# A change to a kernel

A Trainium2 kernel in raw Bass. Each change is traced through the code before it is run; then its result is given, and at the end why.

## The inputs

From the reference program:

~~~python
D_MODEL = 1024
BATCH = 1
SEQ = 1024
DEPTH = 2
GRID_W = 64
CTX_LEN = 256
RMS_EPS = 1e-6
DN_HEADS = 4
DN_DK = 128
DN_DV = 128
DN_CHUNK = 64
QKV_CONV = 3
SC_WIDTH = 512
SC_CONV = 3
DN_QK_W = DN_HEADS * DN_DK
DN_V_W = DN_HEADS * DN_DV
QKV_W = 2 * DN_QK_W + DN_V_W
C_GATE = QKV_W
C_ALPHA = C_GATE + DN_V_W
C_BETA = C_ALPHA + 2 * DN_HEADS
C_SC = C_BETA + 2 * DN_HEADS
IN0_COLS = C_SC + 3 * SC_WIDTH
MIX0_WIDTH = DN_V_W + SC_WIDTH
ATT_HEADS = 16
ATT_KV_HEADS = 4
GQA_GROUP = ATT_HEADS // ATT_KV_HEADS
ATT_HD = 64
WINDOW = 128
Q_BLOCK = 128
ROPE_BASE = 10000.0
IN1_COLS = (ATT_HEADS + 2 * ATT_KV_HEADS) * ATT_HD
MIX1_WIDTH = ATT_HEADS * ATT_HD
N_GROUPS = 4
EXPERTS_PER_GROUP = 8
N_EXPERTS = N_GROUPS * EXPERTS_PER_GROUP
TOP_K = 2
D_EXPERT = 512
MOE_BLOCK = 128
N_EVEN = (DEPTH + 1) // 2
N_ODD = DEPTH // 2
kernel_name = 'hybrid_deltanet_shortconv_swa_hmoe_prefix_dit'
F32 = jnp.float32
_drawn_inputs = setup_inputs
def setup_inputs(seed: int = 0) -> dict:
    key = jax.random.key(seed)
    ks = jax.random.split(key, 24)
    D = D_MODEL
    def nrm(k, shape, fan):
        return jax.random.normal(k, shape, F32) * (fan ** -0.5)
    def std(k, shape):
        return jax.random.normal(k, shape, F32)
    dt = jnp.exp(jax.random.uniform(ks[13], (N_EVEN, 2, DN_HEADS), F32,
                                    minval=math.log(1e-3), maxval=math.log(1e-1)))
    return {
        'x': std(ks[0], (BATCH, SEQ, D)),
        'c': std(ks[1], (BATCH, D)),
        'ctx': std(ks[2], (BATCH, CTX_LEN, D)),
        'c_ctx': std(ks[3], (D,)),
        'ada_w': nrm(ks[4], (DEPTH, D, 6 * D), D),
        'ada_b': 0.02 * std(ks[5], (DEPTH, 6 * D)),
        'norm_mix': 1.0 + 0.1 * std(ks[6], (DEPTH, D)),
        'norm_ffn': 1.0 + 0.1 * std(ks[7], (DEPTH, D)),
        'norm_final': 1.0 + 0.1 * std(ks[8], (D,)),
        'ab_w_in': nrm(ks[9], (N_EVEN, D, IN0_COLS), D),
        'ab_conv_qkv': nrm(ks[10], (N_EVEN, QKV_CONV, QKV_W), QKV_CONV),
        'ab_conv_sc': nrm(ks[11], (N_EVEN, SC_CONV, SC_WIDTH), SC_CONV),
        'ab_a_log': jnp.log(jax.random.uniform(ks[12], (N_EVEN, 2, DN_HEADS), F32, minval=1.0, maxval=16.0)),
        'ab_dt_bias': dt + jnp.log(-jnp.expm1(-dt)),
        'ab_out_norm': 1.0 + 0.1 * std(ks[14], (N_EVEN, DN_DV)),
        'ab_w_out': nrm(ks[15], (N_EVEN, MIX0_WIDTH, D), MIX0_WIDTH),
        'at_w_in': nrm(ks[16], (N_ODD, D, IN1_COLS), D),
        'at_sink': 0.5 * std(ks[17], (N_ODD, ATT_HEADS)),
        'at_w_out': nrm(ks[18], (N_ODD, MIX1_WIDTH, D), MIX1_WIDTH),
        'moe_w_group': nrm(ks[19], (DEPTH, D, N_GROUPS), D),
        'moe_w_expert': nrm(ks[20], (DEPTH, D, N_EXPERTS), D),
        'moe_w1': nrm(ks[21], (DEPTH, N_EXPERTS, D, D_EXPERT), D),
        'moe_w3': nrm(ks[22], (DEPTH, N_EXPERTS, D, D_EXPERT), D),
        'moe_w2': nrm(ks[23], (DEPTH, N_EXPERTS, D_EXPERT, D), D_EXPERT),
    }
def setup_inputs(seed=0):
    import zlib
    import numpy as np
    out = dict(_drawn_inputs(seed))
    spreads = {}
    factors = {'at_sink': 8.0}
    for name, (base, spread) in spreads.items():
        noise = np.random.default_rng([zlib.crc32(name.encode()), seed]).standard_normal(out[name].shape)
        drawn = base * np.exp(spread * noise) if base else spread * noise
        out[name] = jnp.asarray(drawn.astype(out[name].dtype))
    for name, factor in factors.items():
        out[name] = (out[name] * factor).astype(out[name].dtype)
    return out
~~~

## The kernel

This version passes the check below. Parts that the changes do not touch are left out, as marked.

~~~python
from contextlib import ExitStack, contextmanager
import numpy as np
import concourse.bass as bass
import concourse.mybir as mybir
F32 = mybir.dt.float32
I32 = mybir.dt.int32
U32 = mybir.dt.uint32
ACT = mybir.ActivationFunctionType
ALU = mybir.AluOpType
AX = mybir.AxisListType
P = 128
D = 1024
KC = D // P
SEQ, CTX = 1024, 256
# ... lines 15 to 19 left out
NH = 4
W0 = NH * P
ATT_H, ATT_KV, HD = 16, 4, 64
# ... lines 23 to 30 left out
UNIT = P // 2
# ... lines 32 to 35 left out
def primed(n):
    return n + PRIME
# ... lines 38 to 41 left out
    def __init__(self, eng, sem, per=0):
        self.eng, self.sem, self.per, self.base, self.n = eng, sem, per, 0, 0
# ... lines 44 to 64 left out
    def sb(self, name, shape, dt=F32):
        self.ids += 1
        return self.scopes[-1].enter_context(self.nc.sbuf_tensor(f"{name}_{self.ids}", list(shape), dt))
    def sem(self, name, start=PRIME):
        self.ids += 1
        sem = self.nc.alloc_semaphore(f"{name}_{self.ids}")
        self.sems[-1].append(sem)
        if start:
            self.unprimed.append(sem)
        return sem
    def block(self):
        for sem in self.unprimed:
# ... lines 77 to 90 left out
def ds(i, n):
    return bass.ds(i, n)
def modulation(k, l, block=None, banks_free=None):
# ... lines 94 to 119 left out
    if l == 0:
        @block.gpsimd
        def _(pool):
            pool.dma_start(k.eye[:], dr["const_eye"]).then_inc(h_in, 16)
# ... lines 124 to 130 left out
    def _(pe):
        pe.wait_ge(c_silu, 1)
        for g in range(GR):
# ... lines 134 to 137 left out
            for j in range(KC):
                pe.wait_ge(w_in[j], (g + 1) * 16)
                for q in RQ:
                    mm = pe.matmul(bank(g, q)[32 * q:32 * q + 2, :], sc[:, j, :],
                                   w[:, j, q * NW:(q + 1) * NW], start=(j == 0), stop=(j == KC - 1))
                mm.then_inc(piece_used, 1)
# ... lines 144 to 174 left out
def spread_row(k, eng, dst, l, v, m, done):
    row = k.dram["mods"][l, v:v + 1, m * D:(m + 1) * D]
    eng.dma_start(dst, row.to_broadcast([P, D])).then_inc(done, 16)
def norm_mod(k, l, which, first, aT=None, logits=None, early=None):
# ... lines 179 to 181 left out
    S = k.sb("shift_rows", [P, 2, D])
# ... lines 183 to 191 left out
    NL = GROUPS + NE
# ... lines 193 to 203 left out
    def _(sp):
# ... lines 205 to 209 left out
        if moe:
# ... lines 211 to 214 left out
            def body(i, n, v):
                for u in range(2):
                    sp.wait_ge(a_ready, primed(2 * n + u + 1))
                    sp.dma_start(dr["moe_x"][ds(i * 2 * P + u * P, P), :], a[u][:]).then_inc(a_stored[u], 16)
# ... lines 219 to 222 left out
    def _(act):
# ... lines 224 to 229 left out
        def body(i, n, v):
            for u in range(2):
# ... lines 232 to 234 left out
                for half in range(2):
# ... lines 236 to 240 left out
                    nc.scalar.copy(dst, src).then_inc(aT_ready, 1)
# ... lines 242 to 277 left out
    def _(pe):
# ... lines 279 to 281 left out
        def body(i, n, v):
# ... lines 283 to 289 left out
            if moe:
                pe.wait_ge(logits_taken, primed(2 * n))
                for u in range(2):
                    pe.wait_ge(aT_ready, primed(4 * n + 2 * u + 2))
                    for c in range(KC):
                        mm = pe.matmul(k.bank[4 + u][:, 0:NL], fT[:, u, c, :], wr[:, c, :],
                                       start=(c == 0), stop=(c == KC - 1))
                    mm.then_inc(logits_ready, 1)
        passes(pe, body)
def project0(k, aT):
# ... lines 300 to 312 left out
    ones, zero = k.sb("ones", [P, P]), k.sb("zero", [P, D])
# ... lines 314 to 318 left out
    consts_in, ones_set, pads_set = k.sem("consts_in"), k.sem("ones_set"), k.sem("pads_set")
# ... lines 320 to 336 left out
    def _(sp):
# ... lines 338 to 347 left out
        with sp.Fori(1, NH) as h:
            for j in range(PARTS):
                sp.wait_ge(z_ready[j % 2], primed((h - 1) * CNT[j % 2] + use(j) + 1))
                sp.dma_start(w[j][:], src[:, :, ds(h * P + COLS[j], P)]).then_inc(w_in[j], 16)
    def store_channels(eng, part, h):
# ... lines 353 to 355 left out
        eng.dma_start(out[CT:NT, :, ds(h * P, P)].rearrange("t p n -> p t n"),
                      z[:, LAT0:LAT0 + SEQ].rearrange("p (t n) -> p t n", n=P)).then_inc(y_stored, 16)
    @block.gpsimd
    def _(pool):
        nc.gpsimd.memset(ones[:], 1.0).then_inc(ones_set, 1)
# ... lines 361 to 363 left out
        pool.dma_start(more, zero[:].unsqueeze(1).to_broadcast([P, MAXP - 2 * NT, D])).then_inc(cleared, 16)
        with pool.Fori(0, NH) as h:
# ... lines 366 to 368 left out
            for n, part in enumerate((2, 3)):
                pool.wait_ge(turn_taken, primed(h * 6 + 3 * n + 3))
                pool.dma_start(dr["heads"][part, :, :, ds(h * P, P)].rearrange("t p n -> p t n"),
# ... lines 372 to 378 left out
    def _(pe):
        pe.wait_ge(wab_in, primed(16))
        pe.wait_ge(ones_set, primed(1))
        for t in range(NT):
            for j in range(KC):
                mm = pe.matmul(k.bank[7][:, t * 4 * NH:(t + 1) * 4 * NH], aT[:, j, t * P:(t + 1) * P], wab[:, j, :],
                               start=(j == 0), stop=(j == KC - 1))
        mm.then_inc(ab_ready, 1)
        pe.wait_ge(ab_taken, primed(1))
        def part(h, j):
# ... lines 389 to 392 left out
            for n, (at, width) in enumerate(SPANS):
                for c in range(KC):
                    mm = pe.matmul(k.bank[3 * s + n][:, 0:width], w[j][:, c, :], aT[:, c, at:at + width],
                                   start=(c == 0), stop=(c == KC - 1))
            mm.then_inc(z_ready[s], 1)
# ... lines 398 to 401 left out
        def norms(h, n):
            pe.wait_ge(sq_ready, primed(h * 2 + n + 1))
            for s, (at, width) in enumerate(SPANS):
                at += 2 if s else 0
                pe.matmul(aux(h, 3 * n + s)[:, 0:width], ones[:], y[:, at:at + width],
                          start=True, stop=True).then_inc(norm_ready, 1)
        def turns(h, n):
# ... lines 409 to 412 left out
            for g in range(3):
                to = aux(h, 6 + 3 * n + g)
                for q in range(min(4, NT - 4 * g)):
                    t = 4 * g + q
                    at = t * P + (2 if t >= CT else 0)
                    mm = pe.transpose(to[:, q * P:(q + 1) * P], z[:, at:at + P], k.eye[:])
                mm.then_inc(norm_ready, 1)
# ... lines 420 to 432 left out
    def _(act):
        act.wait_ge(ab_ready, primed(1))
        nc.scalar.copy(k.ab[:].rearrange("p t n -> p (t n)"), k.bank[7][:, 0:NT * 4 * NH]).then_inc(ab_taken, 1)
        act.wait_ge(pads_set, primed(1))
        def raw(h, j, dst):
            s = j % 2
            act.wait_ge(z_ready[s], primed(h * CNT[s] + use(j) + 1))
            for n, (at, width) in enumerate(SPANS):
                at += 3 if n else 1
                c = nc.scalar.copy(dst[:, at:at + width], k.bank[3 * s + n][:, 0:width])
# ... lines 443 to 453 left out
        def take_turns(h, n):
            act.wait_ge(bt_free, primed(h * 2 + n))
            for g in range(3):
                act.wait_ge(norm_ready, primed(h * AUX + 6 + 3 * n + g + 1))
                tiles = min(4, NT - 4 * g)
                nc.scalar.copy(bt[:, 4 * g:4 * g + tiles, :].rearrange("p t n -> p (t n)"),
                               k.bank[6 + g % 2 if n == 0 else 7 - g % 2][:, 0:tiles * P]).then_inc(turn_taken, 1)
        with act.Fori(0, NH) as h:
# ... lines 462 to 472 left out
            for m, (at, width) in enumerate(SPANS):
                c = nc.scalar.activation(k.gate[:, ds(h, 1), at:at + width].rearrange("p a n -> p (a n)"),
# ... lines 475 to 482 left out
    def _(dve):
# ... lines 484 to 489 left out
        def conv(h, taps, col):
            c = taps[:, :, ds(h + col, 1)].rearrange("p t a -> p (t a)")
# ... lines 492 to 510 left out
        with dve.Fori(0, NH) as h:
# ... lines 512 to 532 left out
            for n, (at, width) in enumerate(SPANS):
                c = nc.vector.tensor_tensor(k.short[:, ds(h, 1), at:at + width].rearrange("p a n -> p (a n)"),
# ... lines 535 to 538 left out
def delta_scan(k, oT):
    nc, dr = k.nc, k.dram
    R2 = range(2)
    merge = k.sb("merge", [P, 2, LEVELS, P])
    ones = k.sb("ones", [P, P])
# ... lines 544 to 552 left out
    KT, QT, K, V = per_step("KT"), per_step("QT"), per_step("K"), per_dir("V")
# ... lines 554 to 557 left out
    VB, R, VN, VD, S = per_dir("V_beta"), per_dir("R"), per_dir("v_new"), per_dir("v_decayed"), per_dir("S")
    consts_in, ones_set, state_set, stats = k.sem("consts_in"), k.sem("ones_set"), k.sem("state_set"), k.sem("stats")
# ... lines 560 to 564 left out
    g_rows, kk_ready, a_turned, p_ready, dt_ready = (sems(n) for n in ("g_rows", "kk_ready", "a_turned", "p_ready", "dt_ready"))
    ks_ready, vn_ready, o_ready, ds_ready = (sems(n) for n in ("ks_ready", "vn_ready", "o_ready", "ds_ready"))
    e_ready, at_ready, kq_ready, t_ready, pm_ready = (sems(n) for n in ("e_ready", "at_ready", "kq_ready", "t_ready", "pm_ready"))
    tt_ready, r_ready, vd_ready, o_added, s_ready = (sems(n) for n in ("tt_ready", "r_ready", "vd_ready", "o_added", "s_ready"))
# ... lines 569 to 572 left out
    bank = [[k.bank[4 * d + n][:].rearrange("p (h n) -> p h n", h=NH) for n in range(4)] for d in R2]
# ... lines 574 to 583 left out
    def stat(x, t, d):
        return (x[:, ds(t, 1), NH * d:NH * d + NH].rearrange("p a h -> p (a h)").unsqueeze(2)
                .to_broadcast([P, NH, P]))
    def all_heads(x):
        return x.unsqueeze(1).to_broadcast([P, NH, P])
# ... lines 589 to 591 left out
    def _(sp):
        sp.dma_start(merge[:], dr["const_merge"].rearrange("d l p n -> p d l n")).then_inc(consts_in, 16)
        sp.dma_start(alog[:], dr["ab_a_log"].rearrange("a d h -> a (d h)").to_broadcast([P, 2 * NH])).then_inc(consts_in, 16)
        sp.dma_start(dtb[:], dr["ab_dt_bias"].rearrange("a d h -> a (d h)").to_broadcast([P, 2 * NH])).then_inc(consts_in, 16)
        def body(s, i, u, tiles):
            for d in R2:
# ... lines 598 to 600 left out
                for part, dst in enumerate((QT, KT, K)):
                    sp.dma_start(dst[d][u][:].rearrange("p h n -> p (h n)"),
                                 dr["heads"][part, ds(tiles[d], 1)].rearrange("a p n -> p (a n)")).then_inc(tile_in[d][u], 16)
            for d in R2:
                sp.wait_ge(vb_ready[d], primed(s))
                sp.dma_start(V[d][:].rearrange("p h n -> p (h n)"),
                             dr["heads"][3, ds(tiles[d], 1)].rearrange("a p n -> p (a n)")).then_inc(v_in[d], 16)
        passes(sp, body)
    @block.gpsimd
    def _(pool):
        nc.gpsimd.memset(ones[:], 1.0).then_inc(ones_set, 1)
# ... lines 612 to 615 left out
        def body(s, i, u, tiles):
            for d in R2:
                pool.wait_ge(g_rows[d], primed(s))
                nc.gpsimd.tensor_tensor(GU[d][:], all_heads(k.tri[:, d, :]), stat(la, tiles[d], d), ALU.mult).then_inc(rows_in[d], 1)
                nc.gpsimd.tensor_tensor(BI[d][:], all_heads(k.eye[:]), stat(beta, tiles[d], d), ALU.mult).then_inc(rows_in[d], 1)
# ... lines 621 to 624 left out
            for d in R2:
# ... lines 626 to 629 left out
                nc.gpsimd.tensor_tensor(TT[d][:], all_heads(k.eye[:]), TT[d][:], ALU.subtract).then_inc(tt0_ready[d], 1)
            for d in R2:
# ... lines 632 to 634 left out
                pool.wait_ge(r_ready[d], primed(s))
                pool.wait_ge(o_ready[d], primed(s))
                nc.gpsimd.tensor_tensor(QTd[d][:], QT[d][u][:], EG[d][:], ALU.mult).then_inc(qtd_ready[d], 1)
                nc.gpsimd.tensor_tensor(VB[d][:], V[d][:], stat(beta, tiles[d], d), ALU.mult).then_inc(vb_ready[d], 1)
            for d in R2:
                pool.wait_ge(o_ready[d], primed(s + 1))
# ... lines 641 to 643 left out
    def _(act):
# ... lines 645 to 657 left out
        def body(s, i, u, tiles):
# ... lines 659 to 665 left out
            for d in R2:
                act.wait_ge(vn_ready[d], primed(s + 1))
                act.wait_ge(o_ready[d], primed(s))
                nc.scalar.copy(VN[d][:], bank[d][1]).then_inc(vn_copied[d], 1)
        passes(act, body)
    @block.vector
    def _(dve):
        dve.wait_ge(consts_in, primed(48))
        prep = Steps(dve, prep_order)
        bias = dtb[:].unsqueeze(1).to_broadcast(ST)
# ... lines 676 to 679 left out
        prep.link(nc.vector.scalar_tensor_tensor(out=la[:], in0=la[:], scalar=-1.0,
                                                 in1=alog[:].unsqueeze(1).to_broadcast(ST), op0=ALU.mult, op1=ALU.mult))
# ... lines 682 to 694 left out
        def body(s, i, u, tiles):
# ... lines 696 to 709 left out
            for d in R2:
                dve.wait_ge(a_turned[d], primed(s + 1))
                st.link(nc.vector.tensor_tensor(T[d][:], bank[d][0], all_heads(merge[:, d, 0, :]), ALU.mult))
                nc.vector.tensor_tensor(T[d][:], all_heads(k.eye[:]), T[d][:], ALU.subtract).then_inc(t_ready[d], 1)
            for n in range(MERGES):
                for d in R2:
                    dve.wait_ge(p_ready[d], primed(s * MERGES + n + 1))
# ... lines 717 to 730 left out
            for d in R2:
# ... lines 732 to 734 left out
                nc.vector.tensor_tensor(R[d][:], VB[d][:], R[d][:], ALU.subtract).then_inc(r_ready[d], 1)
# ... lines 736 to 738 left out
            for d in R2:
                o = oT[:, :, ds(tiles[d] * P, P)]
                dve.wait_ge(o_ready[d], primed(s + 1))
# ... lines 742 to 749 left out
    def _(pe):
        pe.wait_ge(ones_set, primed(1))
# ... lines 752 to 754 left out
        pe.matmul(flat[0][2][:, 0:2 * NT * NH], ones[:], la[:].rearrange("p t h -> p (t h)"),
# ... lines 756 to 758 left out
        def heads(to, lhs, rhs, start=True, stop=True):
            for h in range(NH):
                mm = pe.matmul(to[:, h, :], lhs[:, h, :], rhs[:, h, :], start=start, stop=stop)
            return mm
        def body(s, i, u, tiles):
            for d in R2:
                pe.wait_ge(rows_in[d], primed(2 * s + 2))
                pe.wait_ge(r_ready[d], primed(s))
                pe.wait_ge(vd_ready[d], primed(s))
                pe.wait_ge(vn_copied[d], primed(s))
                pe.matmul(flat[d][0][:], ones[:], GU[d][:].rearrange("p h n -> p (h n)"), start=True, stop=True)
                pe.matmul(flat[d][1][:], ones[:], BI[d][:].rearrange("p h n -> p (h n)"), start=True,
# ... lines 771 to 777 left out
            for d in R2:
                pe.wait_ge(at_ready[d], primed(s + 1))
                pe.wait_ge(eg_ready[d], primed(s + 1))
                for h in range(NH):
                    mm = pe.transpose(bank[d][0][:, h, :], AT[d][:, h, :], k.eye[:])
                mm.then_inc(a_turned[d], 1)
            for n in range(MERGES):
                for d in R2:
# ... lines 786 to 789 left out
                    heads(bank[d][1], AT[d], T[d]).then_inc(p_ready[d], 1)
# ... lines 791 to 801 left out
            for d in R2:
                pe.wait_ge(r_ready[d], primed(s + 1))
                pe.wait_ge(tt_ready[d], primed((s + 1) * MERGES))
                heads(bank[d][1], TT[d], R[d]).then_inc(vn_ready[d], 1)
            for d in R2:
                pe.wait_ge(vn_copied[d], primed(s + 1))
                pe.wait_ge(qtd_ready[d], primed(s + 1))
                for h in range(NH):
                    pe.matmul(bank[d][2][:, h, :], S[d][:, h, :], QTd[d][:, h, :], start=True, stop=False)
                    mm = pe.matmul(bank[d][2][:, h, :], VN[d][:, h, :], KQ[d][:, h, :], start=False, stop=True)
                mm.then_inc(o_ready[d], 1)
# ... lines 813 to 816 left out
def gate_heads(k, oT, early):
    nc, dr = k.nc, k.dram
    ones, wn = k.sb("ones", [P, P]), k.sb("out_norm", [P, 1])
    sq, r = k.sb("squares", [P, 3, 512]), k.sb("rstd", [P, 3, 512])
    w_in, ones_set, sq_ready, sum_ready = k.sem("w_in"), k.sem("ones_set"), k.sem("sq_ready"), k.sem("sum_ready")
# ... lines 822 to 824 left out
    def span(x, h, at, width):
        return x[:, ds(h, 1), at:at + width].rearrange("p a n -> p (a n)")
# ... lines 827 to 831 left out
    def _(pool):
        nc.gpsimd.memset(ones[:], 1.0).then_inc(ones_set, 1)
# ... lines 834 to 848 left out
    def _(pe):
        pe.wait_ge(ones_set, primed(1))
        with pe.Fori(0, NH) as h:
            for n, (at, width) in enumerate(SPANS):
                pe.wait_ge(sq_ready, primed(h * 3 + n + 1))
                pe.wait_ge(mean_ready, primed(h * 3))
                pe.matmul(k.bank[n][:, 0:width], ones[:], sq[:, n, 0:width], start=True, stop=True).then_inc(sum_ready, 1)
# ... lines 856 to 873 left out
def project_out(k, l, first, lhs, weights):
# ... lines 875 to 885 left out
    def _(pe):
        pe.wait_ge(w_in, primed(weights.all_in))
        for n, t in enumerate(tiles):
            if n >= 2:
                pe.wait_ge(y_scaled, primed(2 * n - 2))
            for half in range(2):
                for c in range(KC):
                    mm = pe.matmul(k.bank[2 * (n % 2) + half][:], lhs(c, t), w[:, c, half * 512:(half + 1) * 512],
                                   start=(c == 0), stop=(c == KC - 1))
                mm.then_inc(y_ready, 1)
# ... lines 896 to 919 left out
def route(k, first, logits, slots, wts, table):
# ... lines 921 to 924 left out
    ones, strict = k.sb("ones", [P, P]), k.sb("strict", [P, P])
# ... lines 926 to 952 left out
    def _(sp):
        sp.dma_start(ramp[:], dr["const_ramp"].to_broadcast([P, P])).then_inc(c_in, 16)
    @block.gpsimd
    def _(pool):
        nc.gpsimd.memset(ones[:], 1.0).then_inc(consts, 1)
        nc.gpsimd.tensor_tensor(strict[:], k.tri[:, 0, :], k.eye[:], ALU.subtract).then_inc(consts, 1)
# ... lines 959 to 976 left out
    def _(pe):
# ... lines 978 to 981 left out
        pe.matmul(k.bank[1][:, 0:T * NE], ones[:], flat, start=True, stop=True).then_inc(counted, 1)
    @block.vector
    def _(dve):
        V = nc.vector
        st = Steps(dve, order)
        G, E = logits[:, :, 0:GROUPS], logits[:, :, GROUPS:].rearrange("p t (g e) -> p t g e", g=GROUPS)
        def cols(x, n):
            return x.unsqueeze(2).to_broadcast([P, T, n])
        def rows(x, n):
            return x[:, 0:n].unsqueeze(1).to_broadcast([P, T, n])
# ... lines 992 to 1002 left out
        st.link(V.tensor_tensor(big[:], E, gh[:].unsqueeze(3).to_broadcast([P, T, GROUPS, PER]), ALU.mult))
# ... lines 1004 to 1012 left out
        for c in range(2):
            st.link(V.tensor_tensor(hot[:, c].rearrange("p t (g e) -> p t g e", g=GROUPS),
                                    gh[:].unsqueeze(3).to_broadcast([P, T, GROUPS, PER]),
                                    eh[:, c].unsqueeze(2).to_broadcast([P, T, GROUPS, PER]), ALU.mult))
# ... lines 1017 to 1031 left out
        st.link(V.tensor_tensor(over[:], run[:].unsqueeze(2).to_broadcast([P, NE, MOST]),
                                thresholds[:].unsqueeze(1).to_broadcast([P, NE, MOST]), ALU.is_gt))
        st.link(V.tensor_reduce(units[:], over[:], AX.X, ALU.add))
        st.link(V.tensor_tensor_scan(incl[:], ones[:, 0:NE], units[:], 0.0, ALU.mult, ALU.add))
        st.link(V.tensor_tensor(excl[:], incl[:], units[:], ALU.subtract))
        st.link(V.tensor_scalar(excl[:], excl[:], float(UNIT), None, ALU.mult))
        st.link(V.tensor_tensor(pos[:], pos[:], excl[:].unsqueeze(1).to_broadcast([P, T, NE]), ALU.add))
# ... lines 1039 to 1044 left out
        st.link(V.tensor_tensor_scan(rank_upto[:], ones[:, 0:NE], active[:], 0.0, ALU.mult, ALU.add))
        st.link(V.tensor_tensor(rank[:], rank_upto[:], active[:], ALU.subtract))
        R = slice(0, NE)
        by_rank = ramp[:, R].unsqueeze(2).to_broadcast([P, NE, NE])
        st.link(V.tensor_tensor(cmp[:, R], rank_upto[:].unsqueeze(1).to_broadcast([P, NE, NE]), by_rank, ALU.is_le))
# ... lines 1050 to 1052 left out
        st.link(V.tensor_tensor(cmp[:, R], rank[:].unsqueeze(1).to_broadcast([P, NE, NE]), by_rank, ALU.is_le))
        st.link(V.tensor_tensor(cmp[:, R], cmp[:, R], units[:].unsqueeze(1).to_broadcast([P, NE, NE]), ALU.mult))
        st.link(V.tensor_reduce(last_unit[:], cmp[:, R], AX.X, ALU.add))
        st.link(V.tensor_scalar(thresholds2[:], ramp[:, 0:MAXP], 2.0, None, ALU.mult))
        st.link(V.tensor_tensor(blocks_of[:], last_unit[:].unsqueeze(2).to_broadcast([P, NE, MAXP]),
                                thresholds2[:].unsqueeze(1).to_broadcast([P, NE, MAXP]), ALU.is_gt))
# ... lines 1059 to 1064 left out
        st.link(V.tensor_tensor(cmp[:], far[:].unsqueeze(1).to_broadcast([P, U, NE]),
                                ramp[:, 0:U].unsqueeze(2).to_broadcast([P, U, NE]), ALU.is_le))
# ... lines 1067 to 1071 left out
        for r in range(RING):
            if r:
                st.link(V.tensor_scalar(triple[:], triple[:], 1.0, None, ALU.add))
            st.link(V.tensor_tensor(cmp[:, :, 0:NR], owner[:].unsqueeze(2).to_broadcast([P, U, NR]),
                                    triple[:].unsqueeze(1).to_broadcast([P, U, NR]), ALU.is_ge))
            st.link(V.tensor_reduce(rounds[:, r], cmp[:, :, 0:NR], AX.X, ALU.add))
        per = tf[:, Table.OF_BLOCK:].rearrange("p (b n) -> p b n", n=Table.PER)
        st.link(V.scalar_tensor_tensor(out=owner[:], in0=rounds[:, 0], scalar=-float(RING), in1=owner[:], op0=ALU.mult, op1=ALU.add))
# ... lines 1080 to 1083 left out
        st.link(V.tensor_tensor(cmp[:, 0:B], tf[:, Table.BLOCKS_UPTO:Table.BLOCKS_UPTO + NE].unsqueeze(1).to_broadcast([P, B, NE]),
                                ramp[:, 0:B].unsqueeze(2).to_broadcast([P, B, NE]), ALU.is_le))
# ... lines 1086 to 1090 left out
        for u in range(2):
# ... lines 1092 to 1094 left out
            st.link(V.tensor_tensor(cmp[:, 0:B, 0:NR], nxt[:].unsqueeze(2).to_broadcast([P, B, NR]),
                                    triple[:].unsqueeze(1).to_broadcast([P, B, NR]), ALU.is_ge))
# ... lines 1097 to 1102 left out
def experts(k, l, first, table):
    nc, dr = k.nc, k.dram
    R2, RR = range(2), range(RING)
# ... lines 1106 to 1128 left out
    def _(sp):
        def entry(base, m, lo, hi):
            return sp.value_load(table[0:1, ds(m + base, 1)], min_val=lo, max_val=hi)
        def load13(m, r, wait=True):
            e = entry(Table.EXPERT, m, 0, NE - 1)
            used = entry(Table.BLOCKS_UPTO, m - RING, 1, MAXP) if wait else None
            for half, name in enumerate(("moe_w1", "moe_w3")):
                if wait:
                    sp.wait_ge((xw1_ready, up_ready)[half], primed(used))
                sp.dma_start(w13[:, r, half, :], dr[name][l, ds(e, 1)].rearrange("a (p j) n -> p (a j n)", p=P)).then_inc(w13_in[r], 16)
        active = sp.value_load(table[0:1, Table.ACTIVE:Table.ACTIVE + 1], min_val=1, max_val=NE)
        sp.wait_ge(idx_in, 16)
        load13(0, 0, wait=False)
# ... lines 1142 to 1150 left out
    def _(pool):
# ... lines 1152 to 1154 left out
        def gather(j):
            if not isinstance(j, int) or j:
                pool.wait_ge(x_in, j * 16)
            nc.gpsimd.tensor_copy(one[:], idx[:, ds(j, 1)]).then_inc(idx_ready, 1)
# ... lines 1159 to 1167 left out
    X, UP, HT, Y = (0, 1), (2, 3), 4, (5, 6)
    @block.tensor
    def _(pe):
        def entry(j, n, hi):
            return pe.value_load(table[0:1, ds(j * Table.PER + (Table.OF_BLOCK + n), 1)], min_val=0, max_val=hi)
# ... lines 1173 to 1176 left out
        def turn_x(j):
# ... lines 1178 to 1181 left out
            for c in range(KC):
                t = pe.transpose(k.bank[X[c // 4]][:, (c % 4) * P:(c % 4 + 1) * P], x[:, c:D:KC], k.eye[:])
            t.then_inc(x_turned, 1)
        def turn_h(j):
            pe.wait_ge(h_ready, primed(j + 1))
            for c in range(FC):
                t = pe.transpose(k.bank[HT][:, c * P:(c + 1) * P], h[:, c:FF:FC], k.eye[:])
# ... lines 1189 to 1191 left out
        def up(j, buf, loads):
# ... lines 1193 to 1196 left out
            def products(r):
                for half in R2:
                    for c in range(KC):
                        for u in R2:
                            mm = pe.matmul(k.bank[UP[half]][u * UNIT:(u + 1) * UNIT, :], xT[:, c, u * UNIT:(u + 1) * UNIT],
                                           w13[:, r if u else ds(buf[0], 1), half, c * FF:(c + 1) * FF].rearrange(
                                               "p n -> p n" if u else "p a n -> p (a n)"),
                                           start=(c == 0), stop=(c == KC - 1))
                    mm.then_inc((xw1_ready, up_ready)[half], 1)
            by_buffer(buf[1], products)
        def down(j):
# ... lines 1208 to 1213 left out
            def products(r):
                for half in R2:
                    for c in range(FC):
                        for u in R2:
                            at = c * D + half * 512
                            mm = pe.matmul(k.bank[Y[half]][u * UNIT:(u + 1) * UNIT, :], hT[:, c, u * UNIT:(u + 1) * UNIT],
                                           w2[:, r if u else ds(buf[0], 1), at:at + 512].rearrange(
                                               "p n -> p n" if u else "p a n -> p (a n)"),
                                           start=(c == 0), stop=(c == FC - 1))
                    mm.then_inc((y0_mm, y_mm)[half], 1)
# ... lines 1224 to 1239 left out
    def _(act):
# ... lines 1241 to 1246 left out
        def turned(j):
# ... lines 1248 to 1250 left out
            nc.scalar.copy(*copy_xT(0)).then_inc(xT_act, 1)
        def second(j):
            act.wait_ge(y_mm, primed(j + 1))
            act.wait_ge(y_stored, primed(j * 16))
            nc.scalar.copy(y[:, 512:], k.bank[Y[1]][:]).then_inc(y_act, 1)
            act.wait_ge(y_act, primed(j + 1))
            act.wait_ge(y_dve, primed(j + 1))
            act.dma_start(dr["moe_y"][ds(j * P, P), :], y[:]).then_inc(y_stored, 16)
        def value(column, lo, hi):
            return act.value_load(table[0:1, ds(column, 1)], min_val=lo, max_val=hi)
        def load2(rank, r):
            e = value(rank + Table.EXPERT, 0, NE - 1)
            act.dma_start(w2[:, r, :], dr["moe_w2"][l, ds(e, 1)].rearrange("a (p j) n -> p (a j n)", p=P)).then_inc(w2_in[r], 16)
# ... lines 1264 to 1316 left out
def combine(k, l, first, slots, wts, final=False):
    nc, dr, H = k.nc, k.dram, k.H
    R2 = range(2)
# ... lines 1320 to 1331 left out
    def _(sp):
        for v in R2:
            spread_row(k, sp, g[:, v, :], l, v, 5, g_in)
        if final:
            sp.dma_start(w[:], dr["norm_final"].rearrange("(a n) -> a n", a=1).to_broadcast([P, D])).then_inc(w_in, 16)
# ... lines 1337 to 1407 left out
def project1(k, aT, weights):
    nc, dr = k.nc, k.dram
    R2 = range(2)
    QW, KW = ATT_H * HD, ATT_KV * HD
    RH = (QW + KW) // HD
    NF = HD // 4
# ... lines 1414 to 1416 left out
    kd = [k.sb(f"k_twice{s}", [P, ATT_KV, 2, HD]) for s in R2]
# ... lines 1418 to 1450 left out
    def _(pe):
        pe.wait_ge(w_in, primed(weights.all_in))
        def project(t):
# ... lines 1454 to 1456 left out
            for g in ((2,) if t < CT else (0, 1, 2)):
                for c in range(KC):
                    mm = pe.matmul(k.bank[3 * s + g][:], aT[:, c, t * P:(t + 1) * P], w[:, c, g * 512:(g + 1) * 512],
                                   start=(c == 0), stop=(c == KC - 1))
            mm.then_inc(z_ready, 1)
        def turn(t):
            s = t % 2
            pe.wait_ge(kd_ready, primed(t + 1))
            for g in ((2,) if t < CT else (0, 1, 2)):
# ... lines 1466 to 1468 left out
                for q in range(4):
# ... lines 1470 to 1472 left out
                    mm = pe.transpose(k.bank[6 + r % 2][:, q * P:(q + 1) * P], src, k.eye[:])
                mm.then_inc(turned, 1)
# ... lines 1475 to 1480 left out
    def _(act):
        for t in range(NT + 1):
            if t < NT:
# ... lines 1484 to 1487 left out
                for g in ((2,) if t < CT else (0, 1, 2)):
                    c = nc.scalar.copy(z[s][:, g * 512:(g + 1) * 512], k.bank[3 * s + g][:])
# ... lines 1490 to 1499 left out
                nc.scalar.copy(kd[s][:], keys.unsqueeze(2).to_broadcast([P, ATT_KV, 2, HD])).then_inc(kd_ready, 1)
            if t > 0:
                u = t - 1
                for g in ((2,) if u < CT else (0, 1, 2)):
                    r = rounds(u) + (g if u >= CT else 0)
                    act.wait_ge(turned, primed(r + 1))
                    nc.scalar.copy(out[u % 2][:, 4 * g:4 * g + 4, :].rearrange("p c n -> p (c n)"),
                                   k.bank[6 + r % 2][:]).then_inc(taken, 1)
    def halves(t):
        s = t % 2
        u = z[s][:, 0:QW + KW].rearrange("p (h a b f) -> p h a b f", a=2, b=2, f=NF)
        cos, sin = (rope[:, t - CT, n].unsqueeze(1).to_broadcast([P, RH, 2, NF]) for n in R2)
# ... lines 1512 to 1535 left out
def attend(k, att, early):
    nc, dr = k.nc, k.dram
    R2 = range(2)
    W, C = 3 * P, CTX
    PAIRS, KVS = ATT_H // 2, ATT_KV
    M, KM = 2 * PAIRS, 2 * KVS
    PASSES = LT // 2
    SCALE = HD ** -0.5
    q, kw = [k.sb(f"q{u}", [P, PAIRS, P]) for u in R2], [k.sb(f"k_win{u}", [P, 3, KVS, P]) for u in R2]
    vw, band = [k.sb(f"v_win{u}", [P, 3, KVS * HD]) for u in R2], [k.sb(f"band{u}", [P, W]) for u in R2]
    kc, vc = k.sb("k_ctx", [P, KVS, C]), k.sb("v_ctx", [P, CT, KVS * HD])
# ... lines 1547 to 1571 stand in the diff
        else:
            pe.wait_ge(pt_act, primed(n * 2 * M + 4 * g + 2 * (x // 3) + x % 3 + 1))
    @block.sync
    def _(sp):
        for t in range(CT):
            sp.dma_start(kc[:, :, t * P:(t + 1) * P], dr["att_k"][LT + 2 + t].rearrange("p (h n) -> p h n", h=KVS)).then_inc(ctx_in, 16)
        sp.dma_start(vc[:], dr["att_v"][LT + 2:].rearrange("t p n -> p t n")).then_inc(ctx_in, 16)
        sp.dma_start(sink[:], dr["at_sink"].to_broadcast([P, ATT_H])).then_inc(ctx_in, 16)
        def load(b, u):
            sp.dma_start(q[u][:].rearrange("p c n -> p (c n)"), dr["att_q"][ds(b, 1)].rearrange("a p n -> p (a n)")).then_inc(blk_in[u], 16)
            sp.dma_start(kw[u][:].rearrange("p t h n -> p t (h n)"), dr["att_k"][ds(b, 3)].rearrange("t p n -> p t n")).then_inc(blk_in[u], 16)
            sp.dma_start(vw[u][:], dr["att_v"][ds(b, 3)].rearrange("t p n -> p t n")).then_inc(blk_in[u], 16)
            sp.dma_start(band[u][:], dr["const_band"][ds(b, 1)].rearrange("a p n -> p (a n)")).then_inc(blk_in[u], 16)
        for u in R2:
            load(u, u)
        early.load(sp)
        with sp.Fori(1, PASSES) as i:
            for u in R2:
                sp.wait_ge(o_ready, primed((i - 1) * KM + (u + 1) * KVS))
                load(i * 2 + u, u)
# ... lines 1592 to 1597 stand in the diff
            pe.wait_ge(p_ready, primed(n * M + m - 1 if m >= 2 else n * M))
            if m % PAIRS == 0:
                pe.wait_ge(blk_in[u], primed(n * 64 + 64))
            rows = [slice(HD * h, HD * h + HD) for h in R2]
            pe.matmul(b[2][:, 0:C], q[u][rows[0], c, :], kc[rows[0], kv, :], start=True, stop=True).then_inc(ctx0_ready, 1)
            pe.matmul(b[1][:, 0:W], q[u][rows[1], c, :], kw[u][rows[1], :, kv, :], start=True, stop=True)
            pe.matmul(b[0][:, 0:W], q[u][rows[0], c, :], kw[u][rows[0], :, kv, :], start=True, stop=True)
            pe.wait_ge(ctx0_ready, primed(n * M + m + 1))
            pe.matmul(b[2][:, C:2 * C], q[u][rows[1], c, :], kc[rows[1], kv, :], start=True, stop=True).then_inc(s_ready, 1)
        def turn(n, m):
            for r in range(3):
# ... lines 1609 to 1615 stand in the diff
                mm.then_inc(turned, 1)
        def output(n, m):
            g = m // 2
# ... lines 1619 to 1627 stand in the diff
                    mm = pe.matmul(to[HD * h:HD * h + HD, 0:2 * P], v, pt[g % 2][:, c, h, :, :],
                                   start=(c == 0), stop=(c == 4))
            mm.then_inc(o_ready, 1)
        with pe.Fori(0, PASSES) as n:
            scores(n, 0)
            scores(n, 1)
            for m in range(M):
                if m + 2 < M:
                    scores(n, m + 2)
                turn(n, m)
                if m % 2:
                    output(n, m)
    @block.scalar
    def _(act):
        act.wait_ge(ctx_in, primed(64))
        def exponentials(n, m):
            s, x = m % 2, small[m % 2]
            b = logit_banks(m)
            act.wait_ge(max_ready, primed(n * M + m + 1))
            act.wait_ge(turned, primed(3 * (n * M) + 3 * (m - 1) if m >= 2 else n * (3 * M)))
            act.wait_ge(inv_ready, primed(n * M + m - 1 if m >= 2 else n * M))
            nc.scalar.activation(x["sink_part"][:], x["sink_part"][:], ACT.Exp)
            for h in R2:
                nc.scalar.activation(pr[s][:, h, 0:W], sm[s][:, h, :], ACT.Exp, bias=x["neg_max"][:, h:h + 1],
                                     scale=SCALE, accum_out=x["sum_win"][:, h:h + 1])
                e = nc.scalar.activation(pr[s][:, h, W:], b[2][:, h * C:(h + 1) * C], ACT.Exp,
                                         bias=x["neg_max"][:, h:h + 1], scale=SCALE, accum_out=x["sum_ctx"][:, h:h + 1])
            e.then_inc(p_ready, 1)
        with act.Fori(0, PASSES) as n:
            exponentials(n, 0)
            for m in range(M):
                if m + 1 < M:
                    exponentials(n, m + 1)
                for h in R2:
                    act.wait_ge(turned, primed(n * (3 * M) + 3 * m + h + 1))
                    g = m // 2
                    if m % 2 == 0 and h == 0:
# ... lines 1665 to 1677 stand in the diff
        dve.wait_ge(ctx_in, primed(64))
        V.tensor_scalar(sink8[:], sink[:], 1.0 / SCALE, None, ALU.mult).then_inc(sink_set, 1)
        dve.wait_ge(sink_set, primed(1))
        st = Steps(dve, order, M * 4)
        def maxima(n, m):
            u, x, b = m // PAIRS, small[m % 2], logit_banks(m)
            if m % PAIRS == 0:
                dve.wait_ge(blk_in[u], primed(n * 64 + 64))
            dve.wait_ge(s_ready, primed(n * M + m + 1))
            heads = slice(2 * (m % PAIRS), 2 * (m % PAIRS) + 2)
            V.tensor_reduce(x["max_ctx"][:], b[2][:].rearrange("p (h n) -> p h n", h=2), AX.X, ALU.max)
            for h in R2:
                r = V.tensor_tensor_reduce(out=sm[m % 2][:, h, :], in0=b[h][:, 0:W], in1=band[u][:], scale=1.0,
                                           scalar=-3e38, op0=ALU.add, op1=ALU.max, accum_out=x["max_win"][:, h:h + 1])
            st.link(r)
            st.link(V.tensor_tensor(x["max_ctx"][:], x["max_ctx"][:], x["max_win"][:], ALU.max))
            st.link(V.tensor_tensor(x["max_ctx"][:], x["max_ctx"][:], sink8[:, heads], ALU.max))
            st.link(V.tensor_scalar(x["neg_max"][:], x["max_ctx"][:], -SCALE, None, ALU.mult))
            V.tensor_tensor(x["sink_part"][:], sink[:, heads], x["neg_max"][:], ALU.add).then_inc(max_ready, 1)
# ... lines 1697 to 1709 stand in the diff
            maxima(n, 1)
            for m in range(M):
                g = m // 2
                u, kv = g // KVS, g % KVS
                divide(n, m)
                if m + 2 < M:
                    maxima(n, m + 2)
                dve.wait_ge(turned, primed(n * (3 * M) + 3 * m + 3))
                if m % 2 == 0:
                    dve.wait_ge(o_ready, primed(n * KM + g - 1 if g >= 2 else n * KM))
                V.tensor_copy(pt[g % 2][:, 4, :, m % 2, :],
# ... lines 1721 to 1728 stand in the diff
    tri = np.stack([i[:, None] <= i[None, :], i[:, None] >= i[None, :]]).astype(np.float32)
    merge = np.zeros((2, LEVELS, P, P), np.float32)
    for n in range(LEVELS):
        pair = (i[:, None] >> (n + 1)) == (i[None, :] >> (n + 1))
        for d, low in enumerate((i[:, None] > i[None, :], i[:, None] < i[None, :])):
            merge[d, n] = pair & low & ((i[:, None] >> n) != (i[None, :] >> n))
    nf = HD // 4
    inv = np.power(np.float32(10000.0), -np.arange(nf, dtype=np.float32) / np.float32(nf)).astype(np.float32)
    pos = np.arange(SEQ)
    angle = np.stack([(pos // 64).astype(np.float32)[:, None] * inv, (pos % 64).astype(np.float32)[:, None] * inv], 1)
    rope = np.stack([np.cos(angle), np.sin(angle)], 1).astype(np.float32)
# ... lines 1740 to 1742 left out
    return {
        "const_eye": np.eye(P, dtype=np.float32),
# ... lines 1745 to 1750 left out
def build(nc, dram):
    k = Kernel(nc, dram)
    with k.scope():
        k.bank = [k.scopes[-1].enter_context(nc.psum_tensor(f"bank{b}", [P, 512], F32)) for b in range(8)]
        k.H = k.sb("H", [P, NT, D])
        k.eye = k.sb("eye", [P, P])
# ... lines 1757 to 1787 left out
        with k.scope():
            att = k.sb("att", [P, KC, SEQ])
            w_out = Early(k, "at_w_out", (0, 1))
            with k.scope():
                attend(k, att, w_out)
            with k.scope():
                project_out(k, 1, CT, lambda c, t: att[:, c, (t - CT) * P:(t - CT + 1) * P], w_out)
# ... lines 1795 to 1798 left out
def kernel(**inputs):
# ... lines 1800 to 1806 left out
    for name, shape, dt in (
# ... lines 1808 to 1812 left out
        ("att_v", (NT + 2, P, ATT_KV * HD), F32),
# ... lines 1814 to 1821 left out
~~~

## The check

Each version is built for the chip and then run in the instruction-level simulator with its race detector on. The run must end, and the outputs must be finite and agree with the reference within bounds. A version can fail by a data race, a semaphore race, a deadlock, NaN or inf, wrong values, a read of memory that it has not written, or a refusal by the build. The simulator fills memory that was never written with NaN and refuses most reads of bytes that still belong to an earlier tile. The race detector takes semaphore waits and drains, with what follows from them, as order. Queue order serves between TensorE's matmuls and transposes, except in the row-tile case below; on another engine it does not order a compute instruction's write after an earlier compute instruction's read, whatever the distance. It also counts as data races, when nothing orders them, two engines on one PSUM bank and 32-partition quadrant, reads included; two matmuls from different row tiles of one tiling mode into one bank and quadrant; and two Pool instructions in which different Q7 cores both read or both write the same 16 partitions, the cores being counted from each operand's start partition. A wait on an engine's compute instruction covers its earlier compute instructions. Most reads of SBUF or PSUM bytes last written under another tensor's name are refused, padding included.

## Change 1, to the kernel above

~~~diff
--- before.py
+++ after.py
@@ -1547,25 +1547,29 @@
     sink, sink8 = k.sb("sink", [P, ATT_H]), k.sb("sink_scaled", [P, ATT_H])
     sm, pr = [k.sb(f"masked{s}", [P, 2, W]) for s in R2], [k.sb(f"probs{s}", [P, 2, W + C]) for s in R2]
     pt = [k.sb(f"probsT{s}", [P, 5, 2, 2, P]) for s in R2]
+    rb = [k.sb(f"inv_rows{s}", [P, 2, P]) for s in R2]
+    ones, dg = k.sb("ones", [P, HD]), [k.sb(f"diag{s}", [P, 2, 2, P]) for s in R2]
     small = [{n: k.sb(f"{n}{s}", [P, 2]) for n in ("max_win", "max_ctx", "neg_max", "sum_win", "sum_ctx",
                                                       "sink_part", "den")} for s in R2]
     ctx_in, blk_in = k.sem("ctx_in"), [k.sem(f"blk_in{u}") for u in R2]
     ctx0_ready = k.sem("ctx0_ready")
     s_ready, max_ready, p_ready, order = k.sem("s_ready"), k.sem("max_ready"), k.sem("p_ready"), k.sem("dve_order")
-    inv_ready, scaled0, scaled1, sink_set = k.sem("inv_ready"), k.sem("scaled0"), k.sem("scaled1"), k.sem("sink_set")
+    inv_ready, diag_ready, ones_set, sink_set = k.sem("inv_ready"), k.sem("diag_ready"), k.sem("ones_set"), k.sem("sink_set")
     turned, pt_act, pt_dve = k.sem("turned"), k.sem("pt_act"), k.sem("pt_dve")
+    r_ready, r_copied = k.sem("r_ready"), k.sem("r_copied")
     o_ready, o_taken, den_order = k.sem("o_ready"), k.sem("o_taken"), k.sem("den_order")
     block = k.block()
     def logit_banks(m):
         return [k.bank[3 * (m % 2) + n] for n in range(3)]
     def fill(m, r):
-        return 7 * (m // 2) + 3 * (m % 2) + r
+        return 8 * (m // 2) + 3 * (m % 2) + r
     def wait_fill(pe, n, f):
-        g, x = (f - 2) // 7, (f - 2) % 7
+        g, x = (f - 2) // 8, (f - 2) % 8
         if f < 2:
-            pe.wait_ge(pt_dve, primed(n * M))
-            pe.wait_ge(o_taken, primed(n * KM))
+            pe.wait_ge((r_copied, o_taken)[f], primed(n * KM))
         elif x == 6:
+            pe.wait_ge(r_copied, primed(n * KM + g + 1))
+        elif x == 7:
             pe.wait_ge(o_taken, primed(n * KM + g + 1))
         elif x % 3 == 2:
             pe.wait_ge(pt_dve, primed(n * M + 2 * g + x // 3 + 1))
@@ -1592,6 +1596,7 @@
     @block.tensor
     def _(pe):
         pe.wait_ge(ctx_in, primed(64))
+        pe.wait_ge(ones_set, primed(1))
         def scores(n, m):
             u, kv, c = m // PAIRS, (m % PAIRS) // 2, m % PAIRS
             b = logit_banks(m)
@@ -1609,7 +1614,7 @@
                 f = fill(m, r)
                 wait_fill(pe, n, f)
                 for h in ((r,) if r < 2 else R2):
-                    pe.wait_ge((scaled0, scaled1)[h], primed(n * M + m + 1))
+                    pe.wait_ge(p_ready, primed(n * M + m + 1))
                     for c in (range(4) if r < 2 else (4,)):
                         at = c * P if r < 2 else h * P
                         mm = pe.transpose(k.bank[6 + f % 2][:, at:at + P], pr[m % 2][:, h, c * P:(c + 1) * P], k.eye[:])
@@ -1619,9 +1624,15 @@
             u, kv = g // KVS, g % KVS
             f = fill(m, 3)
             wait_fill(pe, n, f)
+            pe.wait_ge(diag_ready, primed(n * M + m + 1))
+            for h in R2:
+                mm = pe.matmul(k.bank[6 + f % 2][HD * h:HD * h + HD, 0:2 * P], ones[:], dg[g % 2][:, h, :, :], start=True, stop=True)
+            mm.then_inc(r_ready, 1)
+            f = fill(m, 4)
+            wait_fill(pe, n, f)
+            to = k.bank[6 + f % 2]
             pe.wait_ge(pt_act, primed(n * 2 * M + 2 * m + 2))
             pe.wait_ge(pt_dve, primed(n * M + m + 1))
-            to = k.bank[6 + f % 2]
             for c in range(5):
                 for h in R2:
                     v = vw[u][:, c, kv * HD:(kv + 1) * HD] if c < 3 else vc[:, c - 3, kv * HD:(kv + 1) * HD]
@@ -1665,13 +1676,21 @@
                         act.wait_ge(o_ready, primed(n * KM + g - 1 if g >= 2 else n * KM))
                     nc.scalar.copy(pt[g % 2][:, 0:4, h, m % 2, :],
                                    k.bank[6 + fill(m, h) % 2][:].rearrange("p (c n) -> p c n", c=4)).then_inc(pt_act, 1)
+                if m % 2:
+                    act.wait_ge(r_ready, primed(n * KM + g + 1))
+                    act.wait_ge(o_taken, primed(n * KM + g - 1 if g >= 2 else n * KM))
+                    nc.scalar.copy(rb[g % 2][:], k.bank[6 + fill(m, 3) % 2][:, 0:2 * P].rearrange("p (c n) -> p c n", c=2)).then_inc(r_copied, 1)
     @block.gpsimd
     def _(pool):
+        nc.gpsimd.memset(ones[:], 1.0).then_inc(ones_set, 1)
         with pool.Fori(0, PASSES) as n:
             for m in range(M):
+                g = m // 2
                 pool.wait_ge(inv_ready, primed(n * M + m + 1))
-                nc.gpsimd.tensor_tensor(pr[m % 2][:, 0, :], pr[m % 2][:, 0, :],
-                                        small[m % 2]["den"][:, 0:1].to_broadcast([P, W + C]), ALU.mult).then_inc(scaled0, 1)
+                if m % 2 == 0:
+                    pool.wait_ge(o_ready, primed(n * KM + g - 1 if g >= 2 else n * KM))
+                nc.gpsimd.tensor_tensor(dg[g % 2][:, :, m % 2, :], k.eye[:].unsqueeze(1).to_broadcast([P, 2, P]),
+                                        small[m % 2]["den"][:].unsqueeze(2).to_broadcast([P, 2, P]), ALU.mult).then_inc(diag_ready, 1)
     @block.vector
     def _(dve):
         V = nc.vector
@@ -1697,13 +1716,12 @@
         def divide(n, m):
             x = small[m % 2]
             dve.wait_ge(p_ready, primed(n * M + m + 1))
+            dve.wait_ge(diag_ready, primed(n * M + m - 1 if m >= 2 else n * M))
             V.tensor_tensor(x["den"][:], x["sum_win"][:], x["sum_ctx"][:], ALU.add).then_inc(den_order, 1)
             dve.wait_ge(den_order, primed((n * M + m) * 2 + 1))
             V.tensor_tensor(x["den"][:], x["den"][:], x["sink_part"][:], ALU.add).then_inc(den_order, 1)
             dve.wait_ge(den_order, primed((n * M + m) * 2 + 2))
             V.reciprocal(x["den"][:], x["den"][:]).then_inc(inv_ready, 1)
-            dve.wait_ge(inv_ready, primed(n * M + m + 1))
-            V.tensor_scalar(pr[m % 2][:, 1, :], pr[m % 2][:, 1, :], x["den"][:, 1:2], None, ALU.mult).then_inc(scaled1, 1)
         with dve.Fori(0, PASSES) as n:
             st.at(n)
             maxima(n, 0)
@@ -1721,8 +1739,10 @@
                               k.bank[6 + fill(m, 2) % 2][:, 0:2 * P].rearrange("p (h n) -> p h n", h=2)).then_inc(pt_dve, 1)
                 if m % 2:
                     dve.wait_ge(o_ready, primed(n * KM + g + 1))
-                    V.tensor_copy(att[:, 2 * kv:2 * kv + 2, ds(n * (2 * P) + u * P, P)],
-                                  k.bank[6 + fill(m, 3) % 2][:, 0:2 * P].rearrange("p (c n) -> p c n", c=2)).then_inc(o_taken, 1)
+                    dve.wait_ge(r_copied, primed(n * KM + g + 1))
+                    V.tensor_tensor(att[:, 2 * kv:2 * kv + 2, ds(n * (2 * P) + u * P, P)],
+                                    k.bank[6 + fill(m, 4) % 2][:, 0:2 * P].rearrange("p (c n) -> p c n", c=2),
+                                    rb[g % 2][:], ALU.mult).then_inc(o_taken, 1)
             st.end()
 def constants():
     i = np.arange(P)
~~~

### Trace

1. The diff by hunk.
 - Declarations: new SBUF `rb` ([P,2,P] twice), `ones` [P,64] and `dg` ([P,2,2,P] twice). Semaphores `scaled0`/`scaled1` go; `diag_ready`, `ones_set`, `r_ready`, `r_copied` come. `fill`/`wait_fill` use period 8 on banks 6 and 7.
 - TensorE: waits `ones_set`; `turn` waits `p_ready`; `output` gains two matmuls at fill 3 and moves its products to fill 4.
 - ScalarE: copies bank 6 to `rb` at odd m.
 - Pool: memsets `ones`; builds diagonals in `dg` instead of scaling `pr`.
 - VectorE: `divide` gains a `diag_ready` wait and loses its scaling. The evacuation becomes a multiply by `rb`.

2. Fill numbers. With g=0, m=0 gives fills 0,1,2, m=1 gives 3,4,5, `fill(1,3)`=6 and `fill(1,4)`=7. Group 1 starts at 8. The last group (m=15) ends at 56+7=63. A pass has 64 fills, so bank parity carries over. Reciprocal rows always use bank 6 and outputs bank 7.

3. Does `wait_fill` name the right reader of fill f-2?
 - x=0,1,3,4 give `pt_act` 4g+1, 4g+2, 4g+3, 4g+4, which are the copies (m,h) in order.
 - x=2 gives `pt_dve` 2g+1, and x=5 gives 2g+2.
 - x=6 is `r_copied` g+1, and x=7 is `o_taken` g+1.
 - Fill 0 of pass n follows fill 62 in bank 6: `r_copied` at n*8. Fill 1 follows fill 63: `o_taken` at n*8.
 - Middle case, fill 30 (g=3, x of 28 is 4): `pt_act` 12+2+1+1=16, copy m=7, h=1. Every reuse has its reader, so no bank conflict arises from PE writes to 6 or 7. ACT and DVE never read the same fill, and each next fill in a bank follows the prior reader.

4. Numbers. Pool writes `dg[g % 2][:, :, m % 2, :]` as eye times `den[p,h]`, shape [P,2,P] in all three operands. The matmul gives sum over p of 1*eye[p,q]*den[p,h], i.e. inv[h,q], on all 64 rows of half h, columns (m parity, q). The output product has rhs `pt[g % 2][:, c, h, :, :]`, with the same column order. Then `rb` [P,2,P] lines up with the evacuated [P,2,P]. Division by the sum commutes with the product over keys. The maximum includes the sink, so unnormalised exponentials stay at most about 1. Arithmetic agrees with the old result.

5. Legality of the matmuls. K=128, 64 stationary columns, 256 fp32 output columns, start partitions 0 and 64. These are different column tiles of one full row tile, and the Trainium skill's PSUM page lets different quadrants of one bank be independent under `start`, clearing bits only for quadrants written. The final `tensor_tensor` has one PSUM input and one SBUF input, which the same page permits. Pool touches only SBUF. ScalarE reads bank 6 and writes SBUF.

6. First writes. `ones` is memset by Pool, and PE waits `ones_set` primed(1). `dg` has both halves written before `diag_ready` n*16+m+1 with odd m. `rb` is written whole before `r_copied` g+1. `k.eye` comes from earlier blocks. No unwritten read among the new names.

7. Can Pool overwrite `dg` while PE still reads it? At even m Pool waits `o_ready` n*8+g-1. For g=2 that is output 0, issued on PE after its reciprocal matmuls, so their reads are covered. For g=0,1 the value n*8 covers the whole previous pass. Odd m writes the other column half of the same slot, already guarded by the even trip.

8. Can `rb` be overwritten early? ACT waits `o_taken` n*8+g-1: for g=2, DVE multiply 0; for g<2, all of the last pass. The read side waits `r_copied` g+1. Ordered in both directions.

9. `den`. Pool reads it after `inv_ready` m+1. The next write is `divide(m+2)`, which waits `diag_ready` (m+2)-1=m+1, exactly diagonal m. The removed DVE wait on `inv_ready` also separated the reciprocal from the later add; does DVE have an unordered rewrite now? Pool's diagonal m itself waited on that reciprocal, so `diag_ready` carries the order. For m=0,1 the value n*16 covers m=14,15 of the preceding pass.

10. Other effects of the removed waits.
 - `pr[m%2]` is rewritten by `exponentials(m+2)` after `turned` 3(m+1), meaning all three rounds of m. Pool and DVE no longer touch `pr`, and `turn` waits `p_ready` m+1, the increment on the last activation, after both halves.
 - `sum_win`/`sum_ctx`: ACT waits `inv_ready` m+1 before the rewrite, and the first add precedes that.
 - `sink_part`: the second add is followed by the wait `den_order` 2(n*M+m)+2, before `maxima(m+2)` rewrites it. The reciprocal left without a wait touches only `den`, so `maxima` does not collide with it.

11. Deadlock question, m=1. PE: `scores(3)` needs `p_ready` 2, which ACT gives by `exponentials(1)` in its m=0 trip. `turn(1)` fill 3 waits `pt_act` 2, fill 4 waits `pt_dve` 1, fill 5 waits `pt_act` 3. The ACT m=1 trip first does `exponentials(2)`: `max_ready` 3 from DVE trip 0, `turned` 3, `inv_ready` 1. All are earlier events. Its copies then give `pt_act` 3 and 4.
 Fill 6 needs `pt_act` 4 and `diag_ready` 2. Pool needs `inv_ready` 2 from `divide(1)`, which DVE reaches after `pt_dve` 1. Fill 7 needs `pt_dve` 2, which DVE does before waiting `o_ready` 1. ACT then needs `r_ready` 1 and `o_taken` n*8, copies, and DVE gets both of its values.
 No cycle.

12. Later and last trips. m=2: fill 8 waits `r_copied` 1; ACT's rb copy precedes its trip 2 and depends on nothing from PE trip 2. `scores(4)` waits `p_ready` 3, already given in ACT trip 1. Fill 9 waits `o_taken` 1, from DVE trip 1, whose `maxima(3)` needed only `scores(3)`. At m=5, ACT's rb copy waits `o_taken` 1, long past. At m=15 no look-ahead remains; fills 62 and 63 complete and release pass n+1 with `r_copied` and `o_taken` at 8(n+1).

13. Semaphores. Each new one has a single incrementing engine. Counts per pass are 16 for `diag_ready`, 8 for `r_ready` and `r_copied`, matching the M and KM multipliers. All are made through `k.sem`, so primed like the others. `den_order` and `order` counts are unchanged: `divide` never used `st`.

14. Reloads. SP waits `o_ready` (i-1)*8+(u+1)*4. The last output needs `pt_dve` of that group, after DVE's `maxima` reads of `band[u]`, so dropping the scaling removes no cover.

15. Space. Growth is 2048+256+4096=6400 bytes. Visible attend tensors then come to about 79 KB, with `H` 40,960, `att` 32,768 and a 32 KB weight if whole, near 187 KB against 208 KB. Other resident tensors are not printed, so the total cannot be formed exactly.

16. Weighing. The riskiest new access is Pool's rewrite of `dg` against PE's two products and, beside it, `den` being reused; `pool.wait_ge(o_ready, ...g - 1...)` and the new `diag_ready` wait in `divide` close them. Banks 6 and 7 keep exact release waits and the values agree. No fault was found in the printed lines; the remaining risk is in unseen space or builder limits. The forecast is a pass.

Verdict before the run: it passes the check (chance of passing: 91 in 100).

### Result

The version passed the check. It also gave the right result on a Trainium2 chip.

## Why change 1 passed

A near version failed with a data race:

~~~text
PsumBankConflict: PSUM bank conflict (core 0): PE WRITE(bank6) and the earlier Activation READ(bank6) both use PSUM bank 6, partitions 0-31, and nothing orders them: the earlier instruction is Activation instruction #596 and engine PE is only synchronized with Activation instructions through #595.
Prior Instruction I-10850 : ACT TensorCopy wait:S[o_taken_520]>=R[Activation_tmp_10816] out=[dt.float32@inv_rows0_483_set:[[256, 128], [1, 256]]] in=[dt.float32@bank6_set+256:[[512, 128], [1, 256]]]  update:S[r_copied_518]++1
[cut]
~~~

From that version to this one:

~~~diff
--- before.py
+++ after.py
@@ -1563,11 +1563,12 @@
         return [k.bank[3 * (m % 2) + n] for n in range(3)]
     def fill(m, r):
-        return 7 * (m // 2) + 3 * (m % 2) + r
+        return 8 * (m // 2) + 3 * (m % 2) + r
     def wait_fill(pe, n, f):
-        g, x = (f - 2) // 7, (f - 2) % 7
+        g, x = (f - 2) // 8, (f - 2) % 8
         if f < 2:
-            pe.wait_ge(pt_dve, primed(n * M))
-            pe.wait_ge(o_taken, primed(n * KM))
+            pe.wait_ge((r_copied, o_taken)[f], primed(n * KM))
         elif x == 6:
+            pe.wait_ge(r_copied, primed(n * KM + g + 1))
+        elif x == 7:
             pe.wait_ge(o_taken, primed(n * KM + g + 1))
         elif x % 3 == 2:
@@ -1624,9 +1625,11 @@
             f = fill(m, 3)
             wait_fill(pe, n, f)
-            to = k.bank[6 + f % 2]
             pe.wait_ge(diag_ready, primed(n * M + m + 1))
             for h in R2:
-                mm = pe.matmul(to[HD * h:HD * h + HD, 2 * P:4 * P], ones[:], dg[g % 2][:, h, :, :], start=True, stop=True)
+                mm = pe.matmul(k.bank[6 + f % 2][HD * h:HD * h + HD, 0:2 * P], ones[:], dg[g % 2][:, h, :, :], start=True, stop=True)
             mm.then_inc(r_ready, 1)
+            f = fill(m, 4)
+            wait_fill(pe, n, f)
+            to = k.bank[6 + f % 2]
             pe.wait_ge(pt_act, primed(n * 2 * M + 2 * m + 2))
             pe.wait_ge(pt_dve, primed(n * M + m + 1))
@@ -1677,5 +1680,5 @@
                     act.wait_ge(r_ready, primed(n * KM + g + 1))
                     act.wait_ge(o_taken, primed(n * KM + g - 1 if g >= 2 else n * KM))
-                    nc.scalar.copy(rb[g % 2][:], k.bank[6 + fill(m, 3) % 2][:, 2 * P:4 * P].rearrange("p (c n) -> p c n", c=2)).then_inc(r_copied, 1)
+                    nc.scalar.copy(rb[g % 2][:], k.bank[6 + fill(m, 3) % 2][:, 0:2 * P].rearrange("p (c n) -> p c n", c=2)).then_inc(r_copied, 1)
     @block.gpsimd
     def _(pool):
@@ -1739,5 +1742,5 @@
                     dve.wait_ge(r_copied, primed(n * KM + g + 1))
                     V.tensor_tensor(att[:, 2 * kv:2 * kv + 2, ds(n * (2 * P) + u * P, P)],
-                                    k.bank[6 + fill(m, 3) % 2][:, 0:2 * P].rearrange("p (c n) -> p c n", c=2),
+                                    k.bank[6 + fill(m, 4) % 2][:, 0:2 * P].rearrange("p (c n) -> p c n", c=2),
                                     rb[g % 2][:], ALU.mult).then_inc(o_taken, 1)
             st.end()
~~~

The likeliest break was bank 6: ScalarE copies the reciprocal rows out of it while TensorE continues with the value products. Here the products go to `fill(m, 4)`, always bank 7. The next write to bank 6, fill 8(g+1), passes `pe.wait_ge(r_copied, primed(n * KM + g + 1))`, or for a pass's first fill `(r_copied, o_taken)[f]` at n*8.

The near version put both results in one bank: rows in columns `2 * P:4 * P`, products in 0 to 255. After the row matmuls TensorE waited only for `pt_act` 2m+2 and `pt_dve`, never for `r_copied`. The message names the `inv_rows0` copy as #596, with TensorE synchronized through #595. The other access is likely the first product of the same group, since `pt_act` 2m+2 is incremented by the ScalarE copy just before. Later fills of that bank waited for `o_taken`, which follows `r_copied`. Disjoint columns do not help: the PSUM page and the check both go by bank and 32-partition quadrant.

The unscaled probabilities stay correct because `dg` against `ones` spreads 1/den in the products' own column order, and `rb` multiplies afterwards. The pass came from the simulator, and separately from a chip run.

The trace in hindsight. Step 3 decided it, with step 2: every fill's release wait names the reader of fill f-2, and rows and products occupy different banks. Step 16 names the `dg` rewrite as riskiest; the near run shows the bank 6 copy was at least as exposed, and step 3 had closed it.

Step 15 is false in "near 187 KB": the printed attend tensors give 79,344 bytes, and with 40,960 + 32,768 + 32,768 the sum is 185,840. It also rests on left-out sizes (`NT`, `Early`, other residents). Step 6 takes the wait for `k.eye`'s fill from left-out code, and step 13 the priming. The result settles those doubts: space fits, and the semaphores and `k.eye` hold up.

To carry over. When a second result joins a PSUM bank that another engine evacuates, check that TensorE's next write to that bank and quadrant waits for that evacuation, even at disjoint columns. If it moves to its own bank, recount the fill period, the parity and each release wait.
